# Second norm: per-token root and reciprocal on a [128, 4] tile, spread back over partitions through a diagonal matmul into PSUM

A Trainium2 kernel in raw Bass, reviewed for correctness before it was run.

## The reference

~~~python
import jax, jax.numpy as jnp
from jax import lax
import numpy as np
D_MODEL = 1024
BATCH = 1
SEQ = 1024
DEPTH = 1
MIX_WIDTH = D_MODEL
ATTN_WIDTH = MIX_WIDTH // 2
RET_WIDTH = MIX_WIDTH - ATTN_WIDTH
HEAD_DIM = 64
N_Q_HEADS = ATTN_WIDTH // HEAD_DIM
N_KV_HEADS = 2
GQA_GROUP = N_Q_HEADS // N_KV_HEADS
WINDOW = 128
BLOCK = 128
RET_HEADS = 4
RET_DK = RET_WIDTH // RET_HEADS
RET_DV = RET_WIDTH // RET_HEADS
CHUNK = 128
D_FF = 4 * D_MODEL
EPS = 1e-6
NEG_INF = -1e30
IN_SPLITS = (ATTN_WIDTH, N_KV_HEADS * HEAD_DIM, N_KV_HEADS * HEAD_DIM, RET_HEADS * RET_DK, RET_HEADS * RET_DK, RET_HEADS * RET_DV, RET_WIDTH)
IN_WIDTH = ATTN_WIDTH + 2 * N_KV_HEADS * HEAD_DIM + 2 * RET_HEADS * RET_DK + RET_HEADS * RET_DV + RET_WIDTH
kernel_name = 'hybrid_swa_sink_retention_adaln_block'
def rms_norm(x, gain):
    xf = x.astype(jnp.float32)
    y = xf * lax.rsqrt(jnp.mean(xf * xf, axis=-1, keepdims=True) + EPS)
    return (y * gain.astype(jnp.float32)).astype(x.dtype)
def alibi_slopes(n):
    return jnp.exp2(-8.0 * jnp.arange(1, n + 1, dtype=jnp.float32) / n)
def with_previous_block(t):
    prev = jnp.concatenate([jnp.zeros_like(t[:, :1]), t[:, :-1]], axis=1)
    return jnp.concatenate([prev, t], axis=2)
def sliding_window_sink_attention(q, k, v, q_gain, k_gain, sinks):
    b, s = q.shape[0], q.shape[1]
    nb = s // BLOCK
    q = rms_norm(q, q_gain).reshape(b, nb, BLOCK, N_KV_HEADS, GQA_GROUP, HEAD_DIM)
    k = with_previous_block(rms_norm(k, k_gain).reshape(b, nb, BLOCK, N_KV_HEADS, HEAD_DIM))
    v = with_previous_block(v.reshape(b, nb, BLOCK, N_KV_HEADS, HEAD_DIM))
    scores = jnp.einsum('bnqkgd,bnskd->bnkgqs', q, k, preferred_element_type=jnp.float32) * (HEAD_DIM ** -0.5)
    q_pos = jnp.arange(BLOCK)[:, None]
    k_pos = jnp.arange(2 * BLOCK)[None, :]
    dist = q_pos + BLOCK - k_pos
    valid = (dist >= 0) & (dist < WINDOW)
    valid = valid[None] & ((jnp.arange(nb)[:, None, None] > 0) | (k_pos[None] >= BLOCK))
    bias = -alibi_slopes(N_Q_HEADS)[:, None, None] * dist.astype(jnp.float32)
    scores = scores + bias.reshape(N_KV_HEADS, GQA_GROUP, BLOCK, 2 * BLOCK)
    scores = jnp.where(valid[None, :, None, None], scores, NEG_INF)
    sink = jnp.broadcast_to(sinks.astype(jnp.float32).reshape(N_KV_HEADS, GQA_GROUP, 1, 1), scores.shape[:-1] + (1,))
    probs = jax.nn.softmax(jnp.concatenate([scores, sink], axis=-1), axis=-1)[..., :-1]
    out = jnp.einsum('bnkgqs,bnskd->bnqkgd', probs.astype(v.dtype), v)
    return out.reshape(b, s, ATTN_WIDTH)
def multiscale_retention(q, k, v, g, norm_gain):
    b, s = q.shape[0], q.shape[1]
    nc = s // CHUNK
    f32 = jnp.float32
    qc = q.astype(f32).reshape(b, nc, CHUNK, RET_HEADS, RET_DK)
    kc = k.astype(f32).reshape(b, nc, CHUNK, RET_HEADS, RET_DK) * (RET_DK ** -0.5)
    vc = v.astype(f32).reshape(b, nc, CHUNK, RET_HEADS, RET_DV)
    log_gamma = jnp.log1p(-jnp.exp2(-5.0 - jnp.arange(RET_HEADS, dtype=f32)))
    idx = jnp.arange(CHUNK, dtype=f32)
    rel = idx[:, None] - idx[None, :]
    decay_in = jnp.where(rel >= 0, jnp.exp(log_gamma[:, None, None] * jnp.maximum(rel, 0.0)), 0.0)
    q_decay = jnp.exp(log_gamma[None, :] * (idx[:, None] + 1.0))
    k_decay = jnp.exp(log_gamma[None, :] * (CHUNK - 1.0 - idx[:, None]))
    chunk_decay = jnp.exp(log_gamma * CHUNK)
    inner = jnp.einsum('bnihd,bnjhd->bnhij', qc, kc) * decay_in
    o_inner = jnp.einsum('bnhij,bnjhe->bnihe', inner, vc)
    kv = jnp.einsum('bnjhd,bnjhe->bnhde', kc * k_decay[:, :, None], vc)
    def step(state, kv_n):
        return chunk_decay[None, :, None, None] * state + kv_n, state
    _, prev = lax.scan(step, jnp.zeros((b, RET_HEADS, RET_DK, RET_DV), f32), jnp.moveaxis(kv, 1, 0))
    prev = jnp.moveaxis(prev, 0, 1)
    o_cross = jnp.einsum('bnihd,bnhde->bnihe', qc, prev) * q_decay[:, :, None]
    o = (o_inner + o_cross).reshape(b, s, RET_HEADS, RET_DV)
    mu = jnp.mean(o, axis=-1, keepdims=True)
    var = jnp.mean(jnp.square(o - mu), axis=-1, keepdims=True)
    o = ((o - mu) * lax.rsqrt(var + EPS)).reshape(b, s, RET_WIDTH) * norm_gain.astype(f32)
    return (jax.nn.silu(g.astype(f32)) * o).astype(q.dtype)
def hybrid_layer(x, c_act, norm1_g, norm2_g, w_ada, b_ada, w_in, q_norm_g, k_norm_g, sinks, ret_norm_g, w_out, w_mlp1, w_mlp2):
    b, s = x.shape[0], x.shape[1]
    ada = (c_act @ w_ada + b_ada)[:, None, :]
    shift1, scale1, gate1, shift2, scale2, gate2 = jnp.split(ada, 6, axis=-1)
    h = rms_norm(x, norm1_g) * (1.0 + scale1) + shift1
    proj = h @ w_in
    offsets = np.cumsum(IN_SPLITS)[:-1].tolist()
    aq, ak, av, rq, rk, rv, rg = jnp.split(proj, offsets, axis=-1)
    attn = sliding_window_sink_attention(
        aq.reshape(b, s, N_Q_HEADS, HEAD_DIM),
        ak.reshape(b, s, N_KV_HEADS, HEAD_DIM),
        av.reshape(b, s, N_KV_HEADS, HEAD_DIM),
        q_norm_g, k_norm_g, sinks)
    ret = multiscale_retention(
        rq.reshape(b, s, RET_HEADS, RET_DK),
        rk.reshape(b, s, RET_HEADS, RET_DK),
        rv.reshape(b, s, RET_HEADS, RET_DV),
        rg, ret_norm_g)
    mixed = jnp.concatenate([attn.astype(x.dtype), ret.astype(x.dtype)], axis=-1) @ w_out
    x = x + gate1 * mixed
    h = rms_norm(x, norm2_g) * (1.0 + scale2) + shift2
    x = x + gate2 * (jnp.square(jax.nn.relu(h @ w_mlp1)) @ w_mlp2)
    return x
def setup_inputs(seed: int = 0) -> dict:
    key = jax.random.key(seed)
    ks = jax.random.split(key, 14)
    f32 = jnp.float32
    def normal(k, shape, scale):
        return jax.random.normal(k, shape, f32) * scale
    return {
        'x': normal(ks[0], (BATCH, SEQ, D_MODEL), 1.0),
        'c': normal(ks[1], (BATCH, D_MODEL), 1.0),
        'norm1_g': 1.0 + normal(ks[2], (DEPTH, D_MODEL), 0.05),
        'norm2_g': 1.0 + normal(ks[3], (DEPTH, D_MODEL), 0.05),
        'w_ada': normal(ks[4], (DEPTH, D_MODEL, 6 * D_MODEL), 0.5 * D_MODEL ** -0.5),
        'b_ada': normal(ks[5], (DEPTH, 6 * D_MODEL), 0.02),
        'w_in': normal(ks[6], (DEPTH, D_MODEL, IN_WIDTH), D_MODEL ** -0.5),
        'q_norm_g': 1.0 + normal(ks[7], (DEPTH, HEAD_DIM), 0.05),
        'k_norm_g': 1.0 + normal(ks[8], (DEPTH, HEAD_DIM), 0.05),
        'sinks': normal(ks[9], (DEPTH, N_Q_HEADS), 0.5),
        'ret_norm_g': 1.0 + normal(ks[10], (DEPTH, RET_WIDTH), 0.05),
        'w_out': normal(ks[11], (DEPTH, MIX_WIDTH, D_MODEL), MIX_WIDTH ** -0.5),
        'w_mlp1': normal(ks[12], (DEPTH, D_MODEL, D_FF), D_MODEL ** -0.5),
        'w_mlp2': normal(ks[13], (DEPTH, D_FF, D_MODEL), D_FF ** -0.5),
    }
def reference(x, c, norm1_g, norm2_g, w_ada, b_ada, w_in, q_norm_g, k_norm_g, sinks, ret_norm_g, w_out, w_mlp1, w_mlp2):
    c_act = jax.nn.silu(c)
    for layer in range(DEPTH):
        x = hybrid_layer(x, c_act, norm1_g[layer], norm2_g[layer], w_ada[layer], b_ada[layer], w_in[layer],
                         q_norm_g[layer], k_norm_g[layer], sinks[layer], ret_norm_g[layer], w_out[layer],
                         w_mlp1[layer], w_mlp2[layer])
    return x
_drawn_inputs = setup_inputs
def setup_inputs(seed=0):
    import zlib
    import numpy as np
    out = dict(_drawn_inputs(seed))
    spreads = {}
    factors = {'norm1_g': 3.787,
     'q_norm_g': 8.0,
     'k_norm_g': 8.0,
     'sinks': 200.0,
     'ret_norm_g': 7.364,
     'norm2_g': 8.0}
    for name, (base, spread) in spreads.items():
        noise = np.random.default_rng([zlib.crc32(name.encode()), seed]).standard_normal(out[name].shape)
        drawn = base * np.exp(spread * noise) if base else spread * noise
        out[name] = __import__('jax').numpy.asarray(drawn.astype(out[name].dtype))
    for name, factor in factors.items():
        out[name] = (out[name] * factor).astype(out[name].dtype)
    return out
~~~

## The kernel before

This version passed the check below.

Parts that the change does not touch are left out, as marked.

~~~python
from contextlib import ExitStack
import concourse.bass as bass
from concourse import mybir
F32 = mybir.dt.float32
F32R = mybir.dt.float32r
ALU = mybir.AluOpType
ACT = mybir.ActivationFunctionType
AX_X = mybir.AxisListType.X
P = 128
D = 1024
S = 1024
KT = D // P
NB = S // P
HALF = 512
HEAD = 64
NQ, NKV = 8, 2
GQA = NQ // NKV
RH = 4
FF = 4 * D
EPS = 1e-6
IN_W = 2816
TK, TV, TQ, RQ, RK, RG, RV = 0, 1, 2, 6, 10, 14, 18
N_PROJ = IN_W // P
N_OUT = D // P
XS = 4
QUARTERS = 4
HK = KT // 2
T_A = N_PROJ
T_B = T_A + N_OUT
T_M = T_B + N_OUT
N_TILES = T_M + QUARTERS * 2 * KT
SLOPES = [2.0 ** (-8.0 * (h + 1) / NQ) for h in range(NQ)]
MASKED = 1e33
C_ID, C_ONE, C_BLK, C_DIST, C_DEC, C_QDEC, C_KDEC = 0, 128, 256, 384, 640, 1152, 1664
C_CHUNK = 1668
C_W = 1672
# ... lines 37 to 54 left out
def hybrid_layer(nc, x, c, norm1_g, norm2_g, w_ada, b_ada, w_in, q_norm_g, k_norm_g, sinks,
                 ret_norm_g, w_out, w_mlp1, w_mlp2, consts, x_spill, out):
    ctx = ExitStack()
    with ctx:
        KB = 1024
        BASE = 16512
        ACTS, REG, WTS, TMP = BASE, BASE + 64 * KB, BASE + 160 * KB, BASE + 184 * KB
# ... lines 62 to 86 left out
        TMPB = o
        assert TMPB + 16 * KB <= 229368, TMPB + 16 * KB - 229368
        xin = at("xin", [XS, D], REG)
        xt = at("xt", [KT, S], REG + 44 * KB)
        acc = at("acc", [4 * D], REG + 80 * KB)
        wada1 = [at(f"wada1_{k}", [2 * D], off) for k, off in enumerate(
            [REG + (4 * XS + 8 * i) * KB for i in range(3)] + [REG + 88 * KB] + [ACTS + 8 * i * KB for i in range(4)])]
        wada2 = at("wada2", [2, D], REG)
        diag = at("diag", [NB, P], TMPB)
        sqj = at("sqj", [2, D], TMPB + 4 * KB)
        vrow = at("vrow", [P], TMPB + 12 * KB)
        sqb = at("sqb", [2, HALF], TMPB)
        sdq = at("sdq", [2, HALF], TMPB + 4 * KB)
        riq = at("riq", [2, HALF], TMPB + 8 * KB)
        pr = [at("pr0", [GQA, 2 * P], TMPB), at("pr1", [GQA, 2 * P], TMPB + 4 * KB)]
        prt = at("prt", [2, GQA * P], TMPB + 8 * KB)
        vnat = at("vnat", [NB, P], TMPB + 12 * KB)
        kdn = at("kdn", [RH, P], TMPB)
        rvn = at("rvn", [RH, P], TMPB + 2 * KB)
        inn = at("inn", [RH, P], TMPB + 4 * KB)
        inn0 = at("inn0", [RH, P], ACTS + 62 * KB)
        qd = at("qd", [RH, P], TMPB + 6 * KB)
        st = [at(f"st{i}", [RH, P], TMPB + (8 + 2 * i) * KB) for i in range(2)]
        onr = at("onr", [RH, P], TMPB + 12 * KB)
        rvl = at("rvl", [RH, P], TMPB + 14 * KB)
        wo_hi = at("wo_hi", [N_OUT, HK, P], REG + 32 * KB, F32R)
        wo_lo = at("wo_lo", [N_OUT, HK, P], REG + 48 * KB, F32R)
        sq2 = at("sq2", [2, HALF], REG + 80 * KB)
        sqa = at("sqa", [2, HALF], REG + 84 * KB)
        sd2 = at("sd2", [2, HALF], REG + 88 * KB)
        rinv2 = at("rinv2", [2, HALF], REG + 92 * KB)
        ht2 = at("ht2", [2, HALF], REG + 64 * KB)
        rel = at("rel", [S], TMPB)
        rsq = at("rsq", [S], TMPB + 4 * KB)
        fin = at("fin", [S], TMPB + 8 * KB)
        ost = [at("ost0", [NB, P], TMPB + 12 * KB), at("ost1", [NB, P], TMPB)]
        ps = ctx.enter_context(nc.psum_tensor("ps", [P, 8, HALF], F32))
        ident = cst[:, C_ID:C_ID + P]
        ones = cst[:, C_ONE:C_ONE + P]
        blk = cst[:, C_BLK:C_BLK + P]
        dist = cst[:, C_DIST:C_DIST + 2 * P]
        HALVES = [slice(0, HALF), slice(HALF, S)]
        def flat(ap):
            return ap.rearrange("p a b -> p (a b)")
        def bank_pair(slot):
            return flat(ps[:, 2 * slot:2 * slot + 2, :])
        def tile_of(tensor, m):
            return flat(tensor[:, bass.ds(m, 1), :])
        def tokens(n):
            return slice(n * P, (n + 1) * P)
        def sem(name):
            return ctx.enter_context(nc.semaphore(name))
        s_cst, s_vrow, s_sink = sem("consts_loaded"), sem("vectors_loaded"), sem("sinks_loaded")
        s_c, s_id = sem("c_loaded"), sem("identity_loaded")
        s_xin = [sem(f"x_loaded_{n}") for n in range(NB)]
# ... lines 142 to 149 left out
        s_evp, s_eva, s_evb, s_evm = (sem(n) for n in ("proj_stored", "out_a_added", "out_b_added", "mlp_evacuated"))
        s_vt, s_vec, s_ct = sem("vectors_transposed"), sem("vectors_ready"), sem("c_act_ready")
        s_xtp, s_xt, s_ssq, s_sd = sem("x_transposed"), sem("xt_ready"), sem("x_squares"), sem("x_sd")
        s_diag, s_hnp = sem("diag_ready"), sem("x_scaled_transposed")
        s_acc, s_adat, s_adar = sem("ada_partial_done"), sem("ada_turned"), sem("ada_banks_read")
        s_hn, s_v1, s_hi1, s_act1, s_act1p = (sem("x_over_rms"), sem("modulated"), sem("modulated_hi"),
                                              sem("modulated_lo_by_vector"), sem("modulated_lo_by_pool"))
        s_dve = sem("vector_step")
        s_sqb, s_qss, s_sdq, s_riq, s_qn = (sem("qk_squares"), sem("qk_sums"), sem("qk_sd"), sem("qk_rms_inverse"),
                                            sem("qk_normed"))
        s_gate, s_last0 = sem("ret_gate_ready"), sem("last_proj_first_half_done")
        s_vtr, s_vn = sem("v_transposed"), sem("v_natural")
        s_sc, s_add, s_nm, s_exp, s_pn = (sem("scores_done"), sem("scores_biased"), sem("neg_max_ready"),
                                          sem("exp_done"), sem("probs_ready"))
        s_pt, s_pe, s_pv, s_ao = (sem("probs_transposed"), sem("probs_t_ready"), sem("attention_done"),
                                  sem("attention_stored"))
        s_ahi, s_amix = sem("attention_hi"), sem("attention_split")
        s_rt, s_rvn, s_kdn = sem("ret_kv_transposed"), sem("ret_v_natural"), sem("ret_k_natural")
        s_in, s_inn, s_qd = sem("inner_done"), sem("inner_decayed"), sem("q_decayed")
        s_o, s_kv, s_st = sem("ret_out_done"), sem("ret_kv_done"), sem("state_ready")
        s_var, s_rsd, s_nmr, s_on = sem("ret_var"), sem("ret_sd"), sem("ret_norm_terms"), sem("ret_normed")
        s_ot, s_rvl, s_rhi, s_rmix = sem("ret_transposed"), sem("ret_gated"), sem("ret_hi"), sem("ret_split")
        s_sq2, s_sqa, s_ss2, s_sd2 = sem("x1_squares"), sem("x1_squares_summed"), sem("x1_sums"), sem("x1_sd")
        s_h2, s_hi2, s_act2 = sem("normed2"), sem("normed2_hi"), sem("normed2_split")
        s_rsq, s_hih, s_hid = sem("relu_squared"), sem("hidden_hi"), sem("hidden_ready")
        s_half, s_ftr, s_ost = sem("last_half_done"), sem("final_transposed"), sem("out_staged")
        out_t = out[0].rearrange("(b p) n -> p b n", p=P)
        block = ctx.enter_context(nc.Block())
        def wait(eng, s, v):
            if not isinstance(v, int) or v > 0:
                eng.wait_ge(s, v)
        def wait_used(eng, t, mlp=False):
            if mlp or (isinstance(t, int) and t >= T_M):
                eng.wait_ge(s_mmm, t - (T_M - 1))
            elif t >= T_A:
                eng.wait_ge(s_mma, 3 if t == T_A else 2 * min(t - T_A + 1, N_OUT))
            elif t >= 0:
                eng.wait_ge(s_mmp, t + 1)
        def n_loads(t):
            return 2 if TQ <= t < TQ + GQA or T_A <= t < T_B else 1
        def loaded(t):
            return 16 * sum(n_loads(v) for v in range(t % 2, t + 1, 2))
        def k_tiles(t):
            return HK if isinstance(t, int) and T_A <= t < T_M else KT
        def pairs(eng, t0, n, step):
            assert t0 >= T_M and t0 + 2 * n < N_TILES
            with eng.Fori(0, n) as i:
                for s in range(2):
                    step(i * 2 + (t0 + s), s, i * 16 + loaded(t0 + s + 1))
        ACC1 = KT + 1
        NU = NB * NKV
        T_ATT = TQ + GQA
        ADA_OPS = 2
        ADA_TURN = {KT * (j + 1) // ADA_OPS + 1: j for j in range(4)}
        assert max(ADA_TURN) < RV and NU == N_PROJ - T_ATT
        OUT_A = [(0, 0), (1, 0), (0, 1), (1, 1)] + [(m, half) for m in range(2, N_OUT) for half in range(2)]
# ... lines 206 to 208 left out
        def _(sp):
# ... lines 210 to 231 left out
            for t in range(T_M):
# ... lines 233 to 242 left out
                elif t < T_B:
                    for g in range(NKV):
                        sp.dma_start(w_raw[g * HEAD:(g + 1) * HEAD, t % 2, 0:HK, :],
                                     w_out_q[g][:, :, tokens(t - T_A)]).then_inc(s_raw[t % 2], 16)
                else:
                    load(t % 2, w_out_r[:, :, tokens(t - T_B)], HK)
# ... lines 249 to 257 left out
            for half in range(2):
                sp.wait_ge(s_ost, KT + half)
                blocks = slice(half * NB // 2, (half + 1) * NB // 2)
                sp.dma_start(out_t[:, blocks, tokens(KT - 1)], ost[1][:, blocks, :]).then_inc(s_last, 16)
            sp.wait_ge(s_last, 32)
        @block.gpsimd
        def _(pool):
# ... lines 265 to 272 left out
            pool.wait_ge(s_vec, 1)
            pool.tensor_scalar(qg8[:, :], vec[:, V_QG:V_QG + 1], HEAD ** -0.5, None, ALU.mult).then_inc(s_vec, 1)
            pool.wait_ge(s_sink, 16)
            pool.tensor_scalar(nsink[:, :], sink[:, :], -1.0, None, ALU.mult).then_inc(s_vec, 1)
            for t in range(2):
                pool.wait_ge(s_whi, t + 1)
# ... lines 279 to 309 left out
            def q_decayed(n):
                wait(pool, s_o, n)
                pool.tensor_tensor(qd[:, :, :], proj[:, RQ:RQ + RH, tokens(n)],
                                   cst[:, C_QDEC:C_QDEC + RH * P].rearrange("p (h n) -> p h n", h=RH),
                                   ALU.mult).then_inc(s_qd, 1)
            pool.wait_ge(s_evp, RQ + RH)
            for m in range(4, KT):
                pool.wait_ge(s_amix, HK + m - 3)
                back(m)
            pool.wait_ge(s_pt, NU)
            for n in range(1, NB):
                q_decayed(n)
            for half in range(2):
                for m in range(KT):
                    u = half * KT + m
                    pool.wait_ge(s_sq2, u + 1)
                    if m:
                        pool.wait_ge(s_sqa, u)
                        pool.tensor_tensor(sqa[:, half, :], sqa[:, half, :], sq2[:, u % 2, :], ALU.add).then_inc(s_sqa, 1)
                    else:
                        pool.tensor_copy(sqa[:, half, :], sq2[:, u % 2, :]).then_inc(s_sqa, 1)
            for m in range(KT - 1):
                pool.wait_ge(s_ost, m + 1)
                pool.dma_start(out_t[:, :, tokens(m)], ost[m % 2][:, :, :]).then_inc(s_out[m % 2], 16)
            pool.wait_ge(s_out[0], 16 * KT // 2)
            pool.wait_ge(s_out[1], 16 * (KT // 2 - 1))
        @block.tensor
        def _(pe):
# ... lines 338 to 348 left out
            def both_tiles(half, part_there, lag=0, done=None):
                for step in range(KT + lag):
                    for s, k in ((0, step), (1, step - lag)):
# ... lines 352 to 357 left out
                        if done is not None and k == KT - 1:
                            mm.then_inc(done, 1)
            pe.wait_ge(s_c, 16)
            pe.wait_ge(s_id, 16)
            pe.transpose(ps[:, 6, 0:KT], vrow[V_C:V_C + KT, :], cst[0:KT, C_ID:C_ID + KT]).then_inc(s_vt, 1)
            for n in range(NB + 1):
# ... lines 364 to 369 left out
                if n:
# ... lines 371 to 374 left out
                    for k in range(KT):
                        mm = pe.matmul(ps[:, 4 + 2 * ((n - 1) % 2) + k // 4, tokens(k % 4)],
                                       xin[:, (n - 1) % XS, tokens(k)], diag[:, n - 1, :], start=True, stop=True)
                    mm.then_inc(s_hnp, 1)
            pe.wait_ge(s_vrow, 16 * 8)
            pe.wait_ge(s_hn, NB)
# ... lines 381 to 390 left out
            def qk_sums(tile):
                i = 0 if tile == TK else tile - TQ + 1
                for half in range(2):
                    u = 2 * i + half
                    pe.wait_ge(s_sqb, u + 1)
                    wait(pe, s_sdq, u - 1)
                    pe.matmul(ps[:, 4 + half, :], blk, sqb[:, half, :], start=True, stop=True).then_inc(s_qss, 1)
            def turn_v():
                pe.wait_ge(s_evp, TV + 1)
# ... lines 400 to 402 left out
            def scores(u):
# ... lines 404 to 409 left out
                for p in range(GQA):
                    mm = pe.matmul(ps[:, 4 + p // 2, (p % 2) * 256 + lo:(p % 2) * 256 + 256],
                                   proj[rows, TQ + p, tokens(n)],
                                   proj[rows, TK, (n - 1) * P + lo:(n + 1) * P], start=True, stop=True)
                mm.then_inc(s_sc, 1)
            def probs_turn(u):
                blocks = (0, 1) if u >= NKV else (1,)
# ... lines 417 to 423 left out
            def attend(u):
# ... lines 425 to 428 left out
                for b in ((0, 1) if n else (1,)):
                    mm = pe.matmul(ps[g * HEAD:(g + 1) * HEAD, 6, :], vnat[:, n - 1 + b, g * HEAD:(g + 1) * HEAD],
                                   prt[:, b, :], start=(b == 0 or n == 0), stop=(b == 1))
                mm.then_inc(s_pv, 1)
            pe.wait_ge(s_wlo, 2)
            pe.wait_ge(s_adar, 2)
# ... lines 435 to 448 left out
            for t in range(2, N_PROJ):
# ... lines 450 to 452 left out
                for half in range(2):
# ... lines 454 to 467 left out
                    if (t, half) == (N_PROJ - 1, 0):
                        mm.then_inc(s_last0, 1)
                mm.then_inc(s_mmp, 1)
                if u >= 1:
                    attend(u - 1)
                if u >= 0:
                    scores(u)
            def ret_in(n):
# ... lines 476 to 485 left out
                for h in range(RH):
                    mm = pe.matmul(ps[:, 4, tokens(h)], proj[:, RK + h, tokens(n)], proj[:, RQ + h, tokens(n)],
                                   start=True, stop=True)
                mm.then_inc(s_in, 1)
            def ret_kv(n):
                pe.wait_ge(s_kdn, n + 1)
                pe.wait_ge(s_rvn, n + 1)
                wait(pe, s_st, n)
                for h in range(RH):
                    mm = pe.matmul(ps[:, 6, tokens(h)], kdn[:, h, :], rvn[:, h, :], start=True, stop=True)
                mm.then_inc(s_kv, 1)
            def ret_out(n):
                pe.wait_ge(s_rvn, n + 1)
# ... lines 499 to 503 left out
                for h in range(RH):
                    bank = ps[:, 5, tokens(h)]
                    mm = pe.matmul(bank, (inn if n else inn0)[:, h, :], rvn[:, h, :], start=True, stop=(n == 0))
                    if n:
                        mm = pe.matmul(bank, qd[:, h, :], st[n % 2][:, h, :], start=False, stop=True)
                mm.then_inc(s_o, 1)
            def ret_turn(n):
                pe.wait_ge(s_on, n + 1)
# ... lines 512 to 515 left out
            for i, (m, half) in enumerate(OUT_A):
# ... lines 517 to 521 left out
                def before(k):
                    if m == 0:
                        pe.wait_ge(s_amix, half * HK + k + 1)
                chain(ps[:, i % 2, :], m % 2, act_hi, act_lo, HALVES[half], HK, 0, before).then_inc(s_mma, 1)
                if i == 0:
                    pe.wait_ge(s_evp, N_PROJ)
                    ret_in(0)
                elif i % 2:
                    n = (i + 1) // 2
                    if n == 1:
                        ret_out(0)
                        probs_turn(NU - 1)
                        ret_in(1)
                        attend(NU - 1)
                        pe.wait_ge(s_ao, NU)
                        ret_kv(0)
                        continue
                    ret_turn(n - 2)
                    if n < NB:
                        ret_kv(n - 1)
                    ret_out(n - 1)
                    if n < NB:
                        ret_in(n)
            def x1_sums(half):
                pe.wait_ge(s_sqa, (half + 1) * KT)
                wait(pe, s_sd2, half)
                pe.matmul(ps[:, 4, :], ones, sqa[:, half, :], start=True, stop=True).then_inc(s_ss2, 1)
            for b in range(2 * N_OUT):
                half, m = divmod(b, N_OUT)
                if half == 0:
                    pe.wait_ge(s_wlo, T_B + m + 1)
                if b < 2:
                    pe.wait_ge(s_eva, 2 * N_OUT - 1 + b)
                elif b < 4:
                    pe.wait_ge(s_kdn if b == 2 else s_rvn, NB)
                wait(pe, s_evb, b - 3)
                if b == 0:
                    pe.wait_ge(s_rmix, NB // 2)
                if b == N_OUT:
                    pe.wait_ge(s_rmix, NB)
                def before(k):
                    if (b, k) == (N_OUT + 1, 1):
                        x1_sums(0)
                chain(ps[:, b % 4, :], m, act_hi, act_lo, HALVES[half], HK, HK, before, wo_hi, wo_lo).then_inc(s_mmb, 1)
                if b == 2:
                    ret_turn(NB - 1)
            def product(t, slot, hi, lo, before=None):
                pe.wait_ge(s_wlo, t + 1)
                pe.wait_ge(s_evm, t - (T_M + 1))
                for half in range(2):
                    mm = chain(ps[:, 2 * slot + half, :], slot, hi, lo, HALVES[half], KT, 0,
                               (lambda k: before(half, k)) if before else None)
                mm.then_inc(s_mmm, 1)
            pe.wait_ge(s_wlo, T_M + 2)
            pe.wait_ge(s_evb, 2 * N_OUT - 1)
            def part_there(u):
                pe.wait_ge(s_act2, u + 1)
                if u == 2:
                    pe.wait_ge(s_evb, 2 * N_OUT)
                    x1_sums(1)
            both_tiles(0, part_there)
            both_tiles(1, part_there, 2, s_mmm)
            for q in range(QUARTERS):
                t0 = T_M + q * 2 * KT
                with pe.Fori(1 if q == 0 else 0, KT // 2) as i:
                    for s in range(2):
                        product(i * 2 + (t0 + s), s, act_hi, act_lo)
                t1 = t0 + KT
                product(t1, 0, hid_hi, hid_lo, lambda half, k: pe.wait_ge(s_hid, q * KT + k + 1) if half == 0 else None)
                product(t1 + 1, 1, hid_hi, hid_lo)
                if q < QUARTERS - 1:
                    with pe.Fori(1, KT // 2) as i:
                        for s in range(2):
                            product(i * 2 + (t1 + s), s, hid_hi, hid_lo)
            def turn(m, halves=(0, 1), evacuated=0):
                pe.wait_ge(s_evm, m + (N_TILES - KT - T_M + 1 + evacuated))
                wait(pe, s_ost, m)
                for half in halves:
                    for n in range(NB // 2):
                        tr = pe.transpose(ps[:, 4 + half, tokens(n)], fin[:, tokens(half * NB // 2 + n)], ident)
                tr.then_inc(s_ftr, 1)
            turn(0)
            with pe.Fori(1, KT // 2 - 1) as i:
                for s in range(2):
                    product(i * 2 + (t1 + s), s, hid_hi, hid_lo)
# ... lines 607 to 620 left out
        def _(act):
# ... lines 622 to 634 left out
            for n in range(NB + 1):
                if n < NB:
# ... lines 637 to 640 left out
                    act.wait_ge(s_ssq, n + 1)
                    act.activation(sd8[:, n:n + 1], ss[:, n:n + 1], ACT.Sqrt, bias=eps[:, :], scale=1.0 / D).then_inc(s_sd, 1)
                    act.wait_ge(s_xtp, n + 1)
                    act.activation(xt[:, :, tokens(n)], bank_pair(n % 2).rearrange("p (k n) -> p k n", k=KT),
# ... lines 645 to 657 left out
            def qk_sd(tile):
                i = 0 if tile == TK else tile - TQ + 1
                for half in range(2):
# ... lines 661 to 663 left out
                    act.activation(sdq[:, half, :], ps[:, 4 + half, :], ACT.Sqrt, bias=eps[:, :],
                                   scale=1.0 / HEAD).then_inc(s_sdq, 1)
            def exps(u):
                i, lo = u % 2, 0 if u >= NKV else P
# ... lines 668 to 687 left out
            for t in range(N_PROJ):
# ... lines 689 to 697 left out
                if t == TV + 2:
                    act.wait_ge(s_vtr, 1)
                    act.activation(flat(vnat[:, :, :]), flat(ps[:, 6:8, :]), ACT.Copy).then_inc(s_vn, 1)
                if u >= 1:
                    probs_copy(u - 1)
# ... lines 703 to 719 left out
            def ret_v(n):
                act.wait_ge(s_rt, n + 1)
                wait(act, s_o, n)
                wait(act, s_kv, n)
                act.activation(flat(rvn[:, :, :]), ps[:, 3, :], ACT.Copy).then_inc(s_rvn, 1)
            def ret_hi(n):
                act.wait_ge(s_rvl, n + 1)
                act.activation(act_hi[:, HK:, tokens(n)], rvl[:, :, :], ACT.Copy).then_inc(s_rhi, 1)
            def ret_norm(n):
                act.wait_ge(s_var, n + 1)
                act.activation(rsd[:, :], mv[:, :, 1], ACT.Sqrt, bias=eps[:, :]).then_inc(s_rsd, 1)
                act.wait_ge(s_nmr, n + 1)
                wait(act, s_ot, n)
                for h in range(RH):
                    on = act.activation(onr[:, h, :], ps[:, 5, tokens(h)], ACT.Identity,
                                        bias=nmr[:, h:h + 1], scale=rri[:, h:h + 1])
                on.then_inc(s_on, 1)
            split_next(T_A)
            ret_v(0)
            exps(NU - 1)
            probs_copy(NU - 1)
            attn_store(NU - 1)
            attn_hi(1)
            for n in range(1, NB + 1):
                if 1 < n < N_OUT - 1 or n == NB:
                    split_next(T_A + n)
                if n >= 2:
                    ret_hi(n - 2)
                if n < NB:
                    ret_v(n)
                if n == N_OUT - 1:
                    act.wait_ge(s_in, NB)
                    act.wait_ge(s_qd, NB - 1)
                    split_next(T_A + n)
                ret_norm(n - 1)
                if n == 1:
                    split_next(T_A + n)
            unit = [0]
            def norm2_sd(half):
                act.wait_ge(s_ss2, half + 1)
                act.activation(sd2[:, half, :], ps[:, 4, :], ACT.Sqrt, bias=eps[:, :], scale=1.0 / D).then_inc(s_sd2, 1)
            def norm2_hi():
                half, k = divmod(unit[0], KT)
                act.wait_ge(s_h2, unit[0] + 1)
                act.activation(act_hi[:, k, HALVES[half]], ht2[:, unit[0] % 2, :], ACT.Identity,
                               bias=ada[:, 3 * KT + k:3 * KT + k + 1]).then_inc(s_hi2, 1)
                unit[0] += 1
            for b in range(2 * N_OUT):
                half, m = divmod(b, N_OUT)
                if 1 <= b <= N_OUT:
                    split_next(T_B + b)
                if b == 2:
                    ret_hi(NB - 1)
                act.wait_ge(s_evb, b + 1)
                wait(act, s_sqa, b - 1)
                act.activation(sq2[:, b % 2, :], x1t[:, m, HALVES[half]], ACT.Square).then_inc(s_sq2, 1)
                if b == N_OUT + 1:
                    norm2_sd(0)
                for _ in range(NORM2_UNITS.get(b, 0)):
                    norm2_hi()
            norm2_sd(1)
            for _ in range(KT):
                norm2_hi()
            def up(q):
                t0 = T_M + q * 2 * KT
# ... lines 785 to 807 left out
            def stage(m, slot):
                act.wait_ge(s_ftr, m + 1)
                if not isinstance(m, int) or m >= 2:
                    act.wait_ge(s_out[slot], (m - slot) * 8)
                act.activation(flat(ost[slot][:, :, :]), flat(ps[:, 4:6, :]), ACT.Copy).then_inc(s_ost, 1)
            t1 = N_TILES - KT
            for m in range(KT - 1):
# ... lines 815 to 825 left out
        def _(dve):
            own = [0]
            def link(ins):
                own[0] += 1
                ins.then_inc(s_dve, 1)
# ... lines 831 to 844 left out
            def ada_step(j, k, row, s_row, u):
                dve.wait_ge(s_row, u)
                if k == 0:
                    dve.tensor_scalar(j, row, ct[:, 0:1], None, ALU.mult).then_inc(s_acc, 1)
                else:
                    dve.scalar_tensor_tensor(out=j, in0=row, scalar=ct[:, k:k + 1], in1=j,
                                             op0=ALU.mult, op1=ALU.add).then_inc(s_acc, 1)
            def rms_diag(n):
                dve.wait_ge(s_sd, n + 1)
                link(dve.reciprocal(rs8[:, n:n + 1], sd8[:, n:n + 1]))
                dve.tensor_scalar(diag[:, n, :], ident, rs8[:, n:n + 1], None, ALU.mult).then_inc(s_diag, 1)
            dve.wait_ge(s_id, 16)
            dve.wait_ge(s_ct, 1)
# ... lines 858 to 890 left out
            for u in range(2 * KT):
                half, k = divmod(u, KT)
                dve.tensor_scalar(hn[:, k, HALVES[half]], hn[:, k, HALVES[half]], a1[:, k:k + 1], ada[:, k:k + 1],
                                  ALU.mult, ALU.add).then_inc(s_v1, 1)
                if u:
                    low1(u - 1)
            low1(2 * KT - 1)
            def qk_norm(tile):
                i = 0 if tile == TK else tile - TQ + 1
                gain = vec[:, V_KG:V_KG + 1] if tile == TK else qg8[:, 0:1]
                for half in range(2):
                    u = 2 * i + half
                    dve.wait_ge(s_sdq, u + 1)
                    wait(dve, s_qn, u - 1)
                    dve.reciprocal(riq[:, half, :], sdq[:, half, :]).then_inc(s_riq, 1)
                    dve.wait_ge(s_riq, u + 1)
                    dve.scalar_tensor_tensor(out=proj[:, tile, HALVES[half]], in0=proj[:, tile, HALVES[half]], scalar=gain,
                                             in1=riq[:, half, :], op0=ALU.mult, op1=ALU.mult).then_inc(s_qn, 1)
            def bias_max(u):
                g, i, lo = u % NKV, u % 2, 0 if u >= NKV else P
# ... lines 911 to 931 left out
            def attn_lo(half):
                for k in range(HK):
                    dve.wait_ge(s_ahi, half * HK + k + 1)
                    dve.tensor_tensor(act_lo[:, k, HALVES[half]], proj[:, TQ + k, HALVES[half]],
                                      act_hi[:, k, HALVES[half]].bitcast(F32), ALU.subtract).then_inc(s_amix, 1)
# ... lines 937 to 964 left out
            def ret_k(n):
# ... lines 966 to 968 left out
                dve.tensor_tensor(kdn[:, :, :], ps[:, 2, :].rearrange("p (h n) -> p h n", h=RH), kdec,
                                  ALU.mult).then_inc(s_kdn, 1)
            def ret_inner(n):
                dve.wait_ge(s_in, n + 1)
# ... lines 973 to 976 left out
                dve.tensor_tensor(flat((inn if n else inn0)[:, :, :]), ps[:, 4, :], cst[:, C_DEC:C_DEC + RH * P],
                                  ALU.mult).then_inc(s_inn, 1)
            def ret_state(n):
                dve.wait_ge(s_kv, n + 1)
                wait(dve, s_o, n)
                new, old = st[(n + 1) % 2], st[n % 2]
                if n == 0:
                    dve.tensor_copy(flat(new[:, :, :]), ps[:, 6, :]).then_inc(s_st, 1)
                    return
                dve.wait_ge(s_st, n)
# ... lines 987 to 1000 left out
            def ret_terms(n):
# ... lines 1002 to 1004 left out
                dve.scalar_tensor_tensor(out=nmr[:, :], in0=mv[:, :, 0], scalar=-1.0, in1=rri[:, :],
                                         op0=ALU.mult, op1=ALU.mult).then_inc(s_nmr, 1)
            def ret_gate(n):
                dve.wait_ge(s_ot, n + 1)
                wait(dve, s_rmix, n)
                dve.tensor_tensor(rvl[:, :, :], ps[:, 7, :].rearrange("p (h n) -> p h n", h=RH),
                                  proj[:, RG:RG + RH, tokens(n)], ALU.mult).then_inc(s_rvl, 1)
            def ret_lo(n):
                dve.wait_ge(s_rhi, n + 1)
                dve.tensor_tensor(act_lo[:, HK:, tokens(n)], rvl[:, :, :], act_hi[:, HK:, tokens(n)].bitcast(F32),
                                  ALU.subtract).then_inc(s_rmix, 1)
            def add_a(i):
# ... lines 1017 to 1020 left out
                dve.scalar_tensor_tensor(out=x1t[:, m, HALVES[half]], in0=ps[:, i % 2, :],
                                         scalar=ada[:, 2 * KT + m:2 * KT + m + 1], in1=x1t[:, m, HALVES[half]],
                                         op0=ALU.mult, op1=ALU.add).then_inc(s_eva, 1)
            dve.wait_ge(s_evp, N_PROJ)
            ret_k(0)
# ... lines 1026 to 1030 left out
            for n in range(1, NB + 1):
# ... lines 1032 to 1042 left out
                    ret_inner(n)
                if n >= 2:
                    ret_lo(n - 2)
                if n == 1:
                    dve.wait_ge(s_evp, RG + RH)
                    for h in range(RH):
                        dve.tensor_scalar(proj[:, RG + h, :], proj[:, RG + h, :], vec[:, V_RET + h:V_RET + h + 1],
                                          None, ALU.mult).then_inc(s_gate, 1)
                    dve.wait_ge(s_gate, RH)
                    split_next(T_A + n)
                if n < NB:
                    add_a(2 * n)
                if n == N_OUT - 1:
                    split_next(T_A + n)
                if n < NB:
                    add_a(2 * n + 1)
            unit = [0]
            def norm2_lo(u):
                half, k = divmod(u, KT)
                dve.wait_ge(s_hi2, u + 1)
                dve.scalar_tensor_tensor(out=act_lo[:, k, HALVES[half]], in0=ht2[:, u % 2, :],
                                         scalar=ada[:, 3 * KT + k:3 * KT + k + 1],
                                         in1=act_hi[:, k, HALVES[half]].bitcast(F32), op0=ALU.add,
                                         op1=ALU.subtract).then_inc(s_act2, 1)
            def norm2_unit():
                u = unit[0]
                half, k = divmod(u, KT)
                if k == 0:
                    dve.wait_ge(s_sd2, half + 1)
                    link(dve.reciprocal(rinv2[:, half, :], sd2[:, half, :]))
                wait(dve, s_act2, u - 1)
                dve.scalar_tensor_tensor(out=ht2[:, u % 2, :], in0=x1t[:, k, HALVES[half]], scalar=a2[:, k:k + 1],
                                         in1=rinv2[:, half, :], op0=ALU.mult, op1=ALU.mult).then_inc(s_h2, 1)
                if k:
                    norm2_lo(u - 1)
                unit[0] += 1
            for b in range(2 * N_OUT):
                half, m = divmod(b, N_OUT)
                if 1 <= b <= N_OUT:
                    split_next(T_B + b)
                dve.wait_ge(s_mmb, b + 1)
                dve.scalar_tensor_tensor(out=x1t[:, m, HALVES[half]], in0=ps[:, b % 4, :],
                                         scalar=ada[:, 2 * KT + m:2 * KT + m + 1], in1=x1t[:, m, HALVES[half]],
                                         op0=ALU.mult, op1=ALU.add).then_inc(s_evb, 1)
                if b == 2:
                    ret_gate(NB - 1)
                    ret_lo(NB - 1)
                for _ in range(NORM2_UNITS.get(b, 0)):
                    norm2_unit()
            norm2_lo(KT - 1)
            for _ in range(KT):
                norm2_unit()
            norm2_lo(2 * KT - 1)
            def square_split(t, m, q):
                dve.wait_ge(s_evm, t - (T_M - 1))
                wait(dve, s_hid, m + q * KT)
                dve.tensor_tensor(rsq[:, :], rel[:, :], rel[:, :], ALU.mult).then_inc(s_rsq, 1)
                dve.wait_ge(s_hih, m + (q * KT + 1))
                dve.tensor_tensor(tile_of(hid_lo, m), rsq[:, :], tile_of(hid_hi, m).bitcast(F32),
                                  ALU.subtract).then_inc(s_hid, 1)
            def up(q):
                t0 = T_M + q * 2 * KT
                def step(t, slot, count):
                    split_lo(t + 1, 1 - slot)
                    square_split(t, t - t0, q)
                return step
            def down(q):
                t1 = T_M + (q * 2 + 1) * KT
                def step(t, slot, count):
                    if not isinstance(t, int) or t + 1 < N_TILES:
                        split_lo(t + 1, 1 - slot)
                    m = t - t1
                    dve.wait_ge(s_mmm, t - (T_M - 1))
                    if q == QUARTERS - 1:
                        wait(dve, s_ftr, m)
                    dve.scalar_tensor_tensor(out=tile_of(x1t, m) if q < QUARTERS - 1 else fin[:, :], in0=bank_pair(slot),
                                             scalar=ada[:, bass.ds(m + 5 * KT, 1)], in1=tile_of(x1t, m),
                                             op0=ALU.mult, op1=ALU.add).then_inc(s_evm, 1)
                return step
            for q in range(QUARTERS):
# ... lines 1123 to 1138 left out
            for half in range(2):
                dve.wait_ge(s_half, half + 1)
                dve.scalar_tensor_tensor(out=fin[:, HALVES[half]], in0=ps[:, 2 + half, :],
                                         scalar=ada[:, 6 * KT - 1:6 * KT], in1=x1t[:, KT - 1, HALVES[half]],
                                         op0=ALU.mult, op1=ALU.add).then_inc(s_evm, 1)
_INS = ["x", "c", "norm1_g", "norm2_g", "w_ada", "b_ada", "w_in", "q_norm_g", "k_norm_g", "sinks", "ret_norm_g",
        "w_out", "w_mlp1", "w_mlp2"]
def kernel(**inputs):
# ... lines 1147 to 1151 left out
    for name in _INS:
        a = np.ascontiguousarray(inputs[name])
        arrays[f"in_{name}_dram"] = a
        args.append(nc.dram_tensor(f"in_{name}_dram", a.shape, mybir.dt.from_np(a.dtype), kind="ExternalInput").ap())
    arrays["shape_constants"] = shape_constants()
    args.append(nc.dram_tensor("shape_constants", (P, C_W), F32, kind="ExternalInput").ap())
    args.append(nc.dram_tensor("x_spill", (KT, P, S), F32, kind="Internal").ap())
    args.append(nc.dram_tensor("out_0_dram", (1, S, D), F32, kind="ExternalOutput").ap())
# ... lines 1160 to 1163 left out
~~~

## The change

The second RMS norm took its square root and reciprocal over full [128, 512] tiles in which every partition held the same values. The new version sums the squares with tokens on the partitions, so the Scalar and Vector engines handle only four columns per half. The Vector engine then builds diagonal blocks from the reciprocals, and a ones matmul spreads them across all partitions into a PSUM bank, which `norm2_unit` reads directly. This takes the wide root and the wide reciprocal of each half off the busy engines, for one wide diagonal product on the Vector engine and a few matmuls.

~~~diff
--- before.py
+++ after.py
@@ -112,10 +112,9 @@
         wo_hi = at("wo_hi", [N_OUT, HK, P], REG + 32 * KB, F32R)
         wo_lo = at("wo_lo", [N_OUT, HK, P], REG + 48 * KB, F32R)
         sq2 = at("sq2", [2, HALF], REG + 80 * KB)
         sqa = at("sqa", [2, HALF], REG + 84 * KB)
-        sd2 = at("sd2", [2, HALF], REG + 88 * KB)
-        rinv2 = at("rinv2", [2, HALF], REG + 92 * KB)
+        diag2 = at("diag2", [NB, P], REG + 88 * KB)
         ht2 = at("ht2", [2, HALF], REG + 64 * KB)
         rel = at("rel", [S], TMPB)
         rsq = at("rsq", [S], TMPB + 4 * KB)
         fin = at("fin", [S], TMPB + 8 * KB)
@@ -170,8 +169,9 @@
         s_var, s_rsd, s_nmr, s_on = sem("ret_var"), sem("ret_sd"), sem("ret_norm_terms"), sem("ret_normed")
         s_ot, s_rvl, s_rhi, s_rmix = sem("ret_transposed"), sem("ret_gated"), sem("ret_hi"), sem("ret_split")
         s_sq2, s_sqa, s_ss2, s_sd2 = sem("x1_squares"), sem("x1_squares_summed"), sem("x1_sums"), sem("x1_sd")
         s_h2, s_hi2, s_act2 = sem("normed2"), sem("normed2_hi"), sem("normed2_split")
+        s_diag2, s_rv2 = sem("x1_diag_ready"), sem("x1_rms_inverse_spread")
         s_rsq, s_hih, s_hid = sem("relu_squared"), sem("hidden_hi"), sem("hidden_ready")
         s_half, s_ftr, s_ost = sem("last_half_done"), sem("final_transposed"), sem("out_staged")
         out_t = out[0].rearrange("(b p) n -> p b n", p=P)
         block = ctx.enter_context(nc.Block())
@@ -544,9 +544,15 @@
                         ret_in(n)
             def x1_sums(half):
                 pe.wait_ge(s_sqa, (half + 1) * KT)
                 wait(pe, s_sd2, half)
-                pe.matmul(ps[:, 4, :], ones, sqa[:, half, :], start=True, stop=True).then_inc(s_ss2, 1)
+                for n in range(HK):
+                    mm = pe.matmul(ps[:, 4, n:n + 1], sqa[:, half, tokens(n)], ones[:, 0:1], start=True, stop=True)
+                mm.then_inc(s_ss2, 1)
+            def x1_spread(half):
+                pe.wait_ge(s_diag2, half + 1)
+                pe.matmul(ps[:, 5 + half, :], ones, flat(diag2[:, half * HK:(half + 1) * HK, :]), start=True,
+                          stop=True).then_inc(s_rv2, 1)
             for b in range(2 * N_OUT):
                 half, m = divmod(b, N_OUT)
                 if half == 0:
                     pe.wait_ge(s_wlo, T_B + m + 1)
@@ -561,8 +567,10 @@
                     pe.wait_ge(s_rmix, NB)
                 def before(k):
                     if (b, k) == (N_OUT + 1, 1):
                         x1_sums(0)
+                    if (b, k) == (N_OUT + 2, 3):
+                        x1_spread(0)
                 chain(ps[:, b % 4, :], m, act_hi, act_lo, HALVES[half], HK, HK, before, wo_hi, wo_lo).then_inc(s_mmb, 1)
                 if b == 2:
                     ret_turn(NB - 1)
             def product(t, slot, hi, lo, before=None):
@@ -578,8 +586,10 @@
                 pe.wait_ge(s_act2, u + 1)
                 if u == 2:
                     pe.wait_ge(s_evb, 2 * N_OUT)
                     x1_sums(1)
+                if u == 4:
+                    x1_spread(1)
             both_tiles(0, part_there)
             both_tiles(1, part_there, 2, s_mmm)
             for q in range(QUARTERS):
                 t0 = T_M + q * 2 * KT
@@ -756,9 +766,10 @@
                     split_next(T_A + n)
             unit = [0]
             def norm2_sd(half):
                 act.wait_ge(s_ss2, half + 1)
-                act.activation(sd2[:, half, :], ps[:, 4, :], ACT.Sqrt, bias=eps[:, :], scale=1.0 / D).then_inc(s_sd2, 1)
+                act.activation(sd8[:, half * HK:(half + 1) * HK], ps[:, 4, 0:HK], ACT.Sqrt, bias=eps[:, :],
+                               scale=1.0 / D).then_inc(s_sd2, 1)
             def norm2_hi():
                 half, k = divmod(unit[0], KT)
                 act.wait_ge(s_h2, unit[0] + 1)
                 act.activation(act_hi[:, k, HALVES[half]], ht2[:, unit[0] % 2, :], ACT.Identity,
@@ -1063,17 +1074,22 @@
                 dve.scalar_tensor_tensor(out=act_lo[:, k, HALVES[half]], in0=ht2[:, u % 2, :],
                                          scalar=ada[:, 3 * KT + k:3 * KT + k + 1],
                                          in1=act_hi[:, k, HALVES[half]].bitcast(F32), op0=ALU.add,
                                          op1=ALU.subtract).then_inc(s_act2, 1)
+            def norm2_diag(half):
+                dve.wait_ge(s_sd2, half + 1)
+                blocks = slice(half * HK, (half + 1) * HK)
+                link(dve.reciprocal(rs8[:, blocks], sd8[:, blocks]))
+                dve.tensor_tensor(diag2[:, blocks, :], ident.unsqueeze(1).broadcast_to([P, HK, P]),
+                                  rs8[:, blocks].unsqueeze(2).broadcast_to([P, HK, P]), ALU.mult).then_inc(s_diag2, 1)
             def norm2_unit():
                 u = unit[0]
                 half, k = divmod(u, KT)
                 if k == 0:
-                    dve.wait_ge(s_sd2, half + 1)
-                    link(dve.reciprocal(rinv2[:, half, :], sd2[:, half, :]))
+                    dve.wait_ge(s_rv2, half + 1)
                 wait(dve, s_act2, u - 1)
                 dve.scalar_tensor_tensor(out=ht2[:, u % 2, :], in0=x1t[:, k, HALVES[half]], scalar=a2[:, k:k + 1],
-                                         in1=rinv2[:, half, :], op0=ALU.mult, op1=ALU.mult).then_inc(s_h2, 1)
+                                         in1=ps[:, 5 + half, :], op0=ALU.mult, op1=ALU.mult).then_inc(s_h2, 1)
                 if k:
                     norm2_lo(u - 1)
                 unit[0] += 1
             for b in range(2 * N_OUT):
@@ -1086,10 +1102,13 @@
                                          op0=ALU.mult, op1=ALU.add).then_inc(s_evb, 1)
                 if b == 2:
                     ret_gate(NB - 1)
                     ret_lo(NB - 1)
+                if b == N_OUT + 1:
+                    norm2_diag(0)
                 for _ in range(NORM2_UNITS.get(b, 0)):
                     norm2_unit()
+            norm2_diag(1)
             norm2_lo(KT - 1)
             for _ in range(KT):
                 norm2_unit()
             norm2_lo(2 * KT - 1)
~~~

## The check

The check is the build for the chip, then a run in the instruction-level simulator with its race detector on. The run must end, and the outputs must be finite and agree with the reference within bounds. The ways it can end:

A. it passes
B. a data race: two accesses to the same memory (SBUF, PSUM or DRAM) that nothing orders, a PSUM bank conflict among them
C. a semaphore race: a wait that different increments can meet, or an increment or clear that is not ordered with a wait and can change what the wait sees
D. deadlock or hang: instructions wait on each other for ever, whether the build finds the cycle, the simulator stops, or the run times out
E. NaN or inf turns up in an output or on the way
F. wrong values: finite, but they differ from the reference by more than the check allows
G. a read of memory that was never written or still holds another tile's data, or an access out of bounds
H. the build refuses the kernel: no space, an operand or instruction that the hardware rules do not allow, or a check of the builder such as low-precision accumulation
I. the chip stops the program with an error

## The review, before the run

**Layout.** `x1_sums` multiplies `sqa[:, half, tokens(n)]` by `ones[:, 0:1]`. Column n, partition p of bank 4 is then the sum for token half·512 + n·128 + p. `norm2_sd` puts the root in `sd8[:, half * HK:(half + 1) * HK]`, and HK = 4 = NB/2. `diag2[p, n, j]` is `ident[p, j]` times `rs8[p, n]`. Summing over p gives `rs8[j, n]` at column n·128 + j of every partition, which is the order of `HALVES[half]`. The off-diagonal products are exact zeros. Scale 1/D and eps are unchanged.

**PSUM bank 4.** Four one-column matmuls, each `start=True, stop=True`, share the bank. Clearing the bits leaves earlier columns' data alone, and nothing accumulates, as in `ret_in`. The second half waits `s_sd2` ≥ 1, after the Scalar read.

**PSUM bank 5, `x1_spread(0)`.** The last writer was `ret_out(7)`. The Vector statistics come before the Scalar reads in `ret_norm(7)`, which end in `s_on` = 8. The Tensor engine waits for that in `ret_turn(NB - 1)` at b = 2, well before b = 10. The next writer is `turn` at the end, long after the norm units.

**PSUM bank 6, `x1_spread(1)`.** The last reader is `ret_state(6)`. Its result feeds `ret_out(7)`, whose wait is in lines not shown but was already needed. Out B uses banks 0–3 through `b % 4`, and `product` uses `2 * slot + half`, so no open group shares bank 4, 5 or 6.

**Deadlock, half 0.**
- PE at b = 9, k = 1 needs `s_sqa` ≥ 8, which comes from b = 0..7.
- ACT at b = 9 waits `s_evb` ≥ 10, squares, then runs `norm2_sd(0)` before any `norm2_hi`.
- DVE at b = 9 has already given `s_evb` = 10 when it enters `norm2_diag(0)`.
- PE at b = 10, k = 3 waits `s_diag2` ≥ 1. Trip 10's own wait ahead of it is only `s_evb` ≥ 7.
- `NORM2_UNITS` is not shown. An entry below b = 9 would already have hung the old version on `s_sd2`. A unit at b = 9 merely waits for PE in b = 10.

**Deadlock, half 1.** This is the place that deserves the least trust, because `norm2_diag(1)` now stands before `norm2_lo(KT - 1)`.
- At that point the loop has run `norm2_lo(0..6)`, so `s_act2` = 7.
- PE needs 3 for u = 2, where `x1_sums(1)` runs, and 5 for u = 4, where `x1_spread(1)` runs.
- ACT has finished its eight `norm2_hi` and goes straight to `norm2_sd(1)`. DVE then gives `s_diag2` = 2, and `norm2_lo(7)` brings `s_act2` to 8 for u = 7.
- Unit 8 waits `s_rv2` ≥ 2, which PE gives at u = 4. No cycle.

**Semaphores.** `s_diag2` and `s_rv2` are each raised by one engine, twice in all, against waits of 1 and 2. `s_ss2` still rises once per half, on the last in-order matmul. `link` is called once per half, as before.

**SBUF reuse.** `diag2` takes 4 KB at REG + 88 KB, exactly the old `sd2` space. Earlier projection, ada and weight uses there precede `s_mmb` = 10, which DVE has waited for. Later hidden tiles come after DVE's wait on `s_rv2` ≥ 2, or through `s_rsq` on the Scalar side. The two halves of `diag2`, `sd8` and `rs8` are disjoint. The first-norm readers of `sd8` and `rs8` are long finished. The `rs8` read after `reciprocal` goes through `link`, as in `rms_diag`.

**Operand rules.** `scalar_tensor_tensor` now has one PSUM tensor input and one from SBUF. The Trainium skill's PSUM page allows at most one from PSUM, so this is legal. The spread writes 512 fp32 columns, exactly one bank. Both inputs of the diagonal product start at partition 0. The one remaining doubt is builder acceptance of `unsqueeze(...).broadcast_to(...)`; no visible line uses it, but the resulting zero-step pattern is ordinary.

**Numerics.** Everything stays fp32; the spread multiplies by one and adds zeros.

Chances: A 0.90, B 0.03, C 0.01, D 0.02, E 0.005, F 0.01, G 0.01, H 0.01, I 0.005.

Forecast: A

## The result

The version passed the check. It also gave the right result on a Trainium2 chip.

## An earlier try

An earlier version of this change deadlocked:

~~~text
DeadlockException: Deadlock detected!
simulate(): machine quiescent with 52 timeline(s) still parked — deadlock:
  core 0 I-3014: parked on DeviceAcquire { device: Engine { engine: PE, component: WAIT_STAGE }, role: OTHER, parts: DeviceParts { mask: 65535, mode: 0 } }
  core 0 I-3014: parked on SemWait { wait: SyncWait { sync_type: semaphore, id: 210, ant_name: Some("x1_diag_ready"), wait_mode: sem_ge_imm, wait_value: Some(1), wait_reg: None }, receive_overhead_ns: 29 }
  core 0 I-3015: parked on DeviceAcquire { device: Engine { engine: PE, component: WAIT_STAGE }, role: OTHER, parts: DeviceParts { mask: 65535, mode: 0 } }
  core 0 I-3016: parked on DeviceAcquire { device: Engine { engine: PE, component: WAIT_STAGE }, role: OTHER, parts: DeviceParts { mask: 65535, mode: 0 } }
  core 0 I-3017: parked on DeviceAcquire { device: Engine { engine: PE, component: WAIT_STAGE }, role: OTHER, parts: DeviceParts { mask: 65535, mode: 0 } }
  core 0 I-3018: parked on DeviceAcquire { device: Engine { engine: PE, component: WAIT_STAGE }, role: OTHER, parts: DeviceParts { mask: 65535, mode: 0 } }
[cut]
~~~

From that version to this one:

~~~diff
--- before.py
+++ after.py
@@ -562,19 +562,19 @@
                     pe.wait_ge(s_kdn if b == 2 else s_rvn, NB)
                 wait(pe, s_evb, b - 3)
                 if b == 0:
                     pe.wait_ge(s_rmix, NB // 2)
                 if b == N_OUT:
                     pe.wait_ge(s_rmix, NB)
                 def before(k):
                     if (b, k) == (N_OUT + 1, 1):
                         x1_sums(0)
-                    if (b, k) == (N_OUT + 2, 0):
+                    if (b, k) == (N_OUT + 2, 3):
                         x1_spread(0)
                 chain(ps[:, b % 4, :], m, act_hi, act_lo, HALVES[half], HK, HK, before, wo_hi, wo_lo).then_inc(s_mmb, 1)
                 if b == 2:
                     ret_turn(NB - 1)
             def product(t, slot, hi, lo, before=None):
                 pe.wait_ge(s_wlo, t + 1)
                 pe.wait_ge(s_evm, t - (T_M + 1))
                 for half in range(2):
                     mm = chain(ps[:, 2 * slot + half, :], slot, hi, lo, HALVES[half], KT, 0,
@@ -1069,47 +1069,51 @@
                     add_a(2 * n + 1)
             unit = [0]
             def norm2_lo(u):
                 half, k = divmod(u, KT)
                 dve.wait_ge(s_hi2, u + 1)
                 dve.scalar_tensor_tensor(out=act_lo[:, k, HALVES[half]], in0=ht2[:, u % 2, :],
                                          scalar=ada[:, 3 * KT + k:3 * KT + k + 1],
                                          in1=act_hi[:, k, HALVES[half]].bitcast(F32), op0=ALU.add,
                                          op1=ALU.subtract).then_inc(s_act2, 1)
+            def norm2_diag(half):
+                dve.wait_ge(s_sd2, half + 1)
+                blocks = slice(half * HK, (half + 1) * HK)
+                link(dve.reciprocal(rs8[:, blocks], sd8[:, blocks]))
+                dve.tensor_tensor(diag2[:, blocks, :], ident.unsqueeze(1).broadcast_to([P, HK, P]),
+                                  rs8[:, blocks].unsqueeze(2).broadcast_to([P, HK, P]), ALU.mult).then_inc(s_diag2, 1)
             def norm2_unit():
                 u = unit[0]
                 half, k = divmod(u, KT)
                 if k == 0:
-                    dve.wait_ge(s_sd2, half + 1)
-                    blocks = slice(half * HK, (half + 1) * HK)
-                    link(dve.reciprocal(rs8[:, blocks], sd8[:, blocks]))
-                    dve.tensor_tensor(diag2[:, blocks, :], ident.unsqueeze(1).broadcast_to([P, HK, P]),
-                                      rs8[:, blocks].unsqueeze(2).broadcast_to([P, HK, P]), ALU.mult).then_inc(s_diag2, 1)
                     dve.wait_ge(s_rv2, half + 1)
                 wait(dve, s_act2, u - 1)
                 dve.scalar_tensor_tensor(out=ht2[:, u % 2, :], in0=x1t[:, k, HALVES[half]], scalar=a2[:, k:k + 1],
                                          in1=ps[:, 5 + half, :], op0=ALU.mult, op1=ALU.mult).then_inc(s_h2, 1)
                 if k:
                     norm2_lo(u - 1)
                 unit[0] += 1
             for b in range(2 * N_OUT):
                 half, m = divmod(b, N_OUT)
                 if 1 <= b <= N_OUT:
                     split_next(T_B + b)
                 dve.wait_ge(s_mmb, b + 1)
                 dve.scalar_tensor_tensor(out=x1t[:, m, HALVES[half]], in0=ps[:, b % 4, :],
                                          scalar=ada[:, 2 * KT + m:2 * KT + m + 1], in1=x1t[:, m, HALVES[half]],
                                          op0=ALU.mult, op1=ALU.add).then_inc(s_evb, 1)
                 if b == 2:
                     ret_gate(NB - 1)
                     ret_lo(NB - 1)
+                if b == N_OUT + 1:
+                    norm2_diag(0)
                 for _ in range(NORM2_UNITS.get(b, 0)):
                     norm2_unit()
+            norm2_diag(1)
             norm2_lo(KT - 1)
             for _ in range(KT):
                 norm2_unit()
             norm2_lo(2 * KT - 1)
             def square_split(t, m, q):
                 dve.wait_ge(s_evm, t - (T_M - 1))
                 wait(dve, s_hid, m + q * KT)
                 dve.tensor_tensor(rsq[:, :], rel[:, :], rel[:, :], ALU.mult).then_inc(s_rsq, 1)
                 dve.wait_ge(s_hih, m + (q * KT + 1))
~~~

## Why

**What decided half 0.** The only semaphore wait in the printed part of the earlier try's message is "I-3014: parked on SemWait … x1_diag_ready … wait_value: Some(1)" on PE. The only PE wait on that semaphore with value 1 is `pe.wait_ge(s_diag2, half + 1)` in `x1_spread(0)`, called once.

Code order in the earlier try:
- PE, b = 9: `x1_sums(0)` at k = 1, then the chain ends and `s_mmb` = 10.
- ACT, b = 9: waits `s_evb` ≥ 10, squares, then `norm2_sd(0)`.
- PE, b = 10: inside the chain it waits `s_diag2` ≥ 1. Only the end of this chain brings `s_mmb` to 11.
- DVE, b = 9: `dve.wait_ge(s_mmb, b + 1)` with 10, then `s_evb` = 10, then any units listed for b = 9.
- DVE, b = 10: waits `s_mmb` ≥ 11, then its add, then any units listed for b = 10.

There the diagonal was built inside the first `norm2_unit`. `NORM2_UNITS` is not printed. Had it listed a unit at b = 9, DVE would have built the diagonal before its wait for 11, and PE would have gone on. The hang therefore implies that the first unit comes at b = 10 or later. DVE then waited for the end of PE's chain 10, and PE waited inside that chain for DVE's diagonal. The printed list is cut before any DVE line, so DVE's side is read from the code.

The present version calls `norm2_diag(0)` under `if b == N_OUT + 1`, after the b = 9 add and before the wait for 11. Its own wait, `s_sd2` ≥ 1, needs PE and ACT at b = 9, the Pool engine's first eight sums and DVE's own b = 9 add, and nothing from trip 10. The first unit now waits on `s_rv2`, which PE raises inside chain 10, before `s_mmb` = 11.

The other edit, k = 0 to k = 3, does not break the cycle, because PE would still wait before chain 10 ends. It gives DVE more time. The two edits were not run apart. HK is 4, so k = 3 is the last index. With k = 4, and if `chain` calls `before` only for its HK indices (its body is left out), the spread would never be issued and unit 0 would wait for ever (not run).

**Half 1.** `norm2_diag(1)` stands before `norm2_lo(KT - 1)`, so `s_act2` is 7 when it waits for `s_sd2` ≥ 2. PE issues `x1_sums(1)` at u = 2 (needs 3) and `x1_spread(1)` at u = 4 (needs 5). Moving the sums to u = 7 would need `s_act2` = 8, which comes only after `norm2_diag(1)`. That would be a cycle (not run). By reading, the earlier placement of the second diagonal, in unit 8, had no cycle either.

**PSUM.** Bank 5 was last read by ACT in `ret_norm(7)`. PE waits `s_on` ≥ 8 in `ret_turn(NB - 1)` at b = 2 and writes the spread at b = 10. `turn` writes bank 5 again only after PE has waited `s_act2` ≥ 8, which follows unit 7's read through `s_h2` and `s_hi2`. Half 1 uses `5 + half`, bank 6, which no printed line writes later. `x1_sums(1)` writes bank 4 again only after `wait(pe, s_sd2, half)`, and `turn` comes after `x1_spread(1)`, whose `s_diag2` ≥ 2 follows ACT's second read. The four one-column matmuls each have `start=True`, so nothing accumulates.

**Numbers.** Token half·512 + n·128 + p sits at column n, partition p. `ones` times the diagonal block puts `rs8[j, n]` at column n·128 + j on every partition, with exact zeros added. A swapped block index would give finite wrong scales (not run).

**Not settled.** Part of the address map, the body of `chain` and part of `both_tiles` are left out. That `diag2` overlaps nothing live, and that no omitted line uses bank 5 or 6 here, rests on the passing run. No run isolates either edit or measures speed.

## On a chip

The chip run also gave the right result, so the numbers are not open for that run. The simulator's timing need not be the chip's: the Trainium skill's PSUM page says a collision in one bank and quadrant is not arbitrated but raises an error and can lose data, so the `s_on`, `s_rv2`, `s_sd2` and `s_act2` waits must hold at any speed; that they do is read from the code.

## The review in hindsight

The forecast was right. The deciding step was placing the engines at the boundary of trips 9 and 10: "DVE at b = 9 has already given `s_evb` = 10 when it enters `norm2_diag(0)`", with PE's wait following in b = 10. It also dealt properly with the unprinted `NORM2_UNITS`, showing that no entry could lie below b = 9.

The ranking was not wrong for this version, but it pointed away from the tighter place. It called half 1 "the place that deserves the least trust", while the earlier try hung in half 0. The half 0 list never states what makes the call's place vital: DVE's next statement after trip 9 is `dve.wait_ge(s_mmb, b + 1)` with 11, which PE can meet only after passing `x1_spread(0)`. One trip later for `norm2_diag(0)` would have closed the cycle, and the printed loops show that.

The half 1 argument, with `s_act2` = 7 against needs of 3 and 5, was sound. The doubt about `unsqueeze(...).broadcast_to(...)` was fair and was settled by the build.

## What to carry to other kernels

When one engine's wait is put inside a matmul chain, find the producer and check that it comes before the producer's own wait for that chain's end. Moving the wait later within the same chain does not break such a cycle; moving the producer ahead of that wait breaks this one, and the producer's own waits must then be checked as well. A step hidden inside a work item inherits the trip at which the item first runs, so look up that trip, or call the step explicitly before the producer's own wait for the end of the chain that needs it.
